# A change to a kernel

A Trainium2 kernel in raw Bass. Each change is traced through the code before it is run; then its result is given, and at the end why.

## The inputs

From the reference program:

~~~python
D_MODEL = 1024
BATCH = 1
SEQ = 512
DEPTH = 1
MEM_LEN = 256
HEAD_DIM = 64
CONV_CH = D_MODEL // 4
ATTN_HEADS = (3 * D_MODEL // 4) // HEAD_DIM
ATTN_WIDTH = ATTN_HEADS * HEAD_DIM
MIX_WIDTH = CONV_CH + ATTN_WIDTH
IN_WIDTH = 2 * CONV_CH + 3 * ATTN_WIDTH
CONV_KERNEL = 31
DILATED_BRANCHES = ((128, 1), (512, 4), (2048, 16))
ROPE_THETA = 10000.0
MEM_HEADS = 4
MEM_HEAD_DIM = D_MODEL // MEM_HEADS
N_GROUPS = 4
EXPERTS_PER_GROUP = 8
N_EXPERTS = N_GROUPS * EXPERTS_PER_GROUP
TOP_K = 2
EXPERT_FF = D_MODEL // 2
DISPATCH_BLOCK = 256
NORM_EPS = 1e-6
LN_EPS = 1e-5
N_HEADS_ATTN = 8
D_ATTN = N_HEADS_ATTN * HEAD_DIM
Q_BLOCK = 128
D_SSM = D_MODEL // 2
SSM_GROUP = 16
N_SSM_GROUPS = D_SSM // SSM_GROUP
SSM_STATE = 64
DT_MIN = 1e-3
DT_MAX = 1e-1
N_EXPERT_GROUPS = 4
N_EXPERTS_2 = N_EXPERT_GROUPS * EXPERTS_PER_GROUP
D_EXPERT = D_MODEL // 4
D_IN_PROJ = 3 * D_ATTN + N_HEADS_ATTN + D_SSM + 2 * D_MODEL
EPS = 1e-6
NEG_INF = -1e30
_drawn_inputs = setup_inputs
def setup_inputs(seed=0):
    out = dict(first_inputs(seed))
    for name, value in second_inputs(seed + 1).items():
        if name != "x":
            out[name + "_2"] = value
    return out
def setup_inputs(seed=0):
    import zlib
    import numpy as np
    out = dict(_drawn_inputs(seed))
    spreads = {}
    factors = {'xattn_norm_g': 4.065,
     'mem_norm_g': 3.891,
     'b_router': 5.224,
     'norm_mix_g_2': 3.472,
     'q_norm_g_2': 8.0,
     'k_norm_g_2': 6.496,
     'ssm_A_re_2': 64.0,
     'ssm_B_re_2': 3.155,
     'ssm_B_im_2': 3.254,
     'b_router_group_2': 28.421,
     'b_router_expert_2': 17.942,
     'b_group': 3.398,
     'norm_ffn_g_2': 5.241}
    for name, (base, spread) in spreads.items():
        noise = np.random.default_rng([zlib.crc32(name.encode()), seed]).standard_normal(out[name].shape)
        drawn = base * np.exp(spread * noise) if base else spread * noise
        out[name] = __import__('jax').numpy.asarray(drawn.astype(out[name].dtype))
    for name, factor in factors.items():
        out[name] = (out[name] * factor).astype(out[name].dtype)
    return out
~~~

## The kernel

This version passes the check below. Parts that the changes do not touch are left out, as marked.

~~~python
import math
from contextlib import ExitStack
import numpy as np
import concourse.bass as bass
from concourse import mybir
P = 128
F32 = mybir.dt.float32
I32 = mybir.dt.int32
ACT = mybir.ActivationFunctionType
ALU = mybir.AluOpType
AX = mybir.AxisListType.X
D = 1024
SEQ = 512
T = SEQ // P
KD = D // P
MEM = 256
MT = MEM // P
CONV = 256
TAPS = 31
HEADS = 12
AW = 768
IN1 = 2816
MEM_HEADS = 4
# ... lines 24 to 32 left out
SS = 16
NU = 4
CH = 64
STEPS = SEQ // CH
PAIR = 512
RING = 4
EXPERT_RING = 6
WORK = 12288
PLACES1 = 9
PLACES2 = 18
EPS = 1e-6
# ... lines 44 to 72 left out
def shared_semaphores():
    shared = {}
    total = {}
    for tag, tiles in (("n1", 4), ("n4", 2), ("nm", 4), ("n5", 0), ("n6", 0), ("n7", 0), ("n9", 0)):
        names = (("sumsq", tiles), ("var", 1), ("rstd", 1), ("xn", tiles), ("turned", KD))
# ... lines 78 to 84 stand in the diff
            names = (("sumsq", 2 * T), ("var", T), ("rstd", T), ("xn", T), ("turned", T))
# ... lines 86 to 106 left out
    shared["x5_norm"] = ("a1_norm", HEADS * T * 2 // 3)
# ... lines 108 to 116 stand in the diff
            base += n
# ... lines 118 to 123 left out
    for what, family, first, n in (("lt", "sp_exp", 3, T), ("lsum", "k_done", 4, T), ("rowtok", "sp_ang", 1, 1),
                                   ("planned", "sp_tab", 1, 1)):
# ... lines 126 to 154 left out
def build(nc, a, out):
    es = ExitStack()
    with es:
# ... lines 158 to 160 left out
        def S(name):
            name = RECYCLED.get(name, name)
            name = SHARED.get(name, (name, 0))[0]
            if name not in sems:
                sems[name] = es.enter_context(nc.semaphore(name))
            return sems[name]
        def since(name):
            return SHARED.get(name, (name, 0))[1]
        ps = es.enter_context(nc.psum_tensor("ps", [P, 8, 512], F32))
        ring = sb("ring", [P, EXPERT_RING, KD * 512])
        spare = ring[:, RING:EXPERT_RING, :].rearrange("p a n -> p (a n)")
        kept = sb("kept", [P, 3 * T * D])
        x = kept[:, 0:T * D].rearrange("p (t n) -> p t n", t=T)
        hT = kept[:, T * D:2 * T * D].rearrange("p (k n) -> p k n", k=KD)
        xn = kept[:, 2 * T * D:3 * T * D].rearrange("p (t n) -> p t n", t=T)
        work = sb("work", [P, WORK])
# ... lines 177 to 179 left out
        junk = sb("junk", [P, D])
        junk2 = spare[:, 0:D]
        st = sb("st", [P, 64])
        halves = sb("halves", [P, 16])
        def col(name, i=0, n=1, p0=0, p1=P):
            return cols[p0:p1, COLS[name][0] + i:COLS[name][0] + i + n]
# ... lines 186 to 200 left out
        stage_n = {"pe": 0, "act": 0, "dve": 0}
        chain_n = {"act": 0, "dve": 0, "pool": 0}
        def end_stage(name, eng):
# ... lines 204 to 209 stand in the diff
            chain_n[name] += 1
            ins.then_inc(S(f"{name}_chain"), 1)
            eng.wait_ge(S(f"{name}_chain"), since(f"{name}_chain") + chain_n[name])
        def accumulate(out_, pairs):
            for i, (l, r) in enumerate(pairs):
                last = nc.tensor.matmul(out_, l, r, start=i == 0, stop=i == len(pairs) - 1)
            return last
# ... lines 217 to 221 left out
        def dense(name, w, c0, c1):
            chunks.append((name, w, c0, c1))
# ... lines 224 to 232 stand in the diff
        for nm in ("g0", "g1", "t0", "h0", "t1", "h1"):
            chunks.append((nm, None, 0, 0))
        dense("glu", a["w_glu_2"][0], 0, 512)
        for nm, c0 in (("q", 0), ("k", 512), ("v", 1024)):
# ... lines 237 to 246 left out
        for i, (nm, w, c0, c1) in enumerate(chunks):
# ... lines 248 to 252 left out
        def weight(nm):
            _, _, slot, kt, w, _ = place[nm]
            return ring[:, slot, 0:kt * w].rearrange("p (k n) -> p k n", k=kt)
        def arrived(pe, nm):
            part, _, slot, _, _, count = place[nm]
            pe.wait_ge(S(f"w_landed{int(part)}_{slot}"), since(f"w_landed{int(part)}_{slot}") + count)
# ... lines 259 to 300 left out
        def norm_act(tag, src, width, tiles, dst, gain, at=0, eps=EPS):
# ... lines 302 to 306 left out
        def transposed_act(tag, dst, gain, n=KD):
# ... lines 308 to 310 left out
        def norm_dve(tag, src, width, tiles, mid, dst, gain, at=0, eps=EPS):
# ... lines 312 to 320 left out
        def transposed_dve(tag, dst, gain, n=KD):
# ... lines 322 to 324 left out
        def norm_pool(tag, tiles, at=0):
            nc.gpsimd.wait_ge(S(tag + "_var"), since(tag + "_var") + 1)
            nc.gpsimd.tensor_tensor(st[:, 16 + at:16 + at + tiles], st[:, 8 + at:8 + at + tiles],
                                    halves[:, 0:tiles], ALU.pow).then_inc(S(tag + "_rstd"), 1)
# ... lines 329 to 345 left out
        k1 = A1.take(6, SEQ)
# ... lines 347 to 362 left out
            def L(i):
                link("dve", dve, i)
# ... lines 365 to 400 left out
                        pe.sem_inc(S("w_used0"), 1)
# ... lines 402 to 412 left out
                pe.sem_inc(S("w_used0"), 1)
# ... lines 414 to 421 left out
        def stage1_act(act):
# ... lines 423 to 447 left out
            for g in range(24):
# ... lines 449 to 454 left out
                elif g < 16:
# ... lines 456 to 461 left out
                    nc.scalar.copy(raw(f), ps[:, g % 6, :]).then_inc(S("raw_ready"), 1)
                    act.wait_ge(S("raw_ready"), f + 1)
                    act.sem_inc(S("g1_out"), 1)
# ... lines 465 to 476 stand in the diff
                                             ACT.Sigmoid).then_inc(S("ln_sig"), 1)
            end_stage("act", act)
        def stage1_dve(dve):
            def L(i):
                link("dve", dve, i)
            L(dve.memset(halves[:, :], -0.5))
            dve.sem_inc(S("halves_set"), 1)
# ... lines 484 to 563 left out
            dve.tensor_scalar(st[:, 32:36], st[:, 24:28], 1.0 / CONV, LN_EPS, ALU.mult, ALU.add).then_inc(S("ln_var"), 1)
            dve.wait_ge(S("ln_rstd"), 1)
# ... lines 566 to 571 stand in the diff
            L(dve.tensor_reduce(st[:, 24:28], jv, AX, ALU.add))
            dve.tensor_scalar(st[:, 32:36], st[:, 24:28], 1.0 / CONV, EPS, ALU.mult, ALU.add).then_inc(S("ln_var"), 1)
# ... lines 574 to 576 left out
        HEAD_SCALE = 0.125
        def ROT(f):
            return f + 1
        def stage1_pool(pool):
# ... lines 581 to 586 left out
            for f in range(12):
                pool.wait_ge(S("rot_c_ready"), f + 1)
                pool.wait_ge(S("swap_used"), f + 1)
                if f == 5:
                    pool.wait_ge(S("zeroed"), 16 * (STEPS - 1))
                dst = q1[:, f, :] if f < 6 else k1[:, f - 6, :]
                nc.gpsimd.tensor_tensor(dst, rot_c(f), rot_s(f), ALU.add).then_inc(S("rotated"), 1)
                pool.wait_ge(S("rotated"), ROT(f))
# ... lines 595 to 600 stand in the diff
        pr1 = lambda i: (junk2 if i % 4 < 2 else work[:, WORK - D:WORK])[:, (i % 2) * 512:(i % 2) * 512 + 512]
        pT1 = lambda hp: (spare[:, 2048:6144] if hp % 2 else kept[:, 2 * T * D:3 * T * D]).rearrange(
            "p (m c q) -> p m c q", m=2, c=4)
# ... lines 604 to 610 stand in the diff
# ... lines 611 to 614 left out
        def attn1_pe(pe):
# ... lines 616 to 621 left out
            def scores(i):
                if i >= 4:
                    pe.wait_ge(S("a1_masked"), since("a1_masked") + i - 2)
                for m in range(2):
                    h, t = head1(i + m)
                    r = slice(64 * m, 64 * m + 64)
                    nc.tensor.matmul(ps[:, (i + m) % 4, :], q1[r, h // 2, t * P:t * P + P], k1[r, h // 2, :],
                                     start=True, stop=True).then_inc(S("a1_scores"), 1)
# ... lines 630 to 642 stand in the diff
                j = i - 4
                if 0 <= j < N1:
# ... lines 645 to 653 left out
# ... lines 654 to 660 stand in the diff
                    pe.wait_ge(S("a1_pT"), since("a1_pT") + 8 * hp + 8)
                    if hp:
                        pe.wait_ge(S("a1_sq"), hp)
                        pe.wait_ge(S("a1_out"), since("a1_out") + hp)
                    for c in range(4):
                        for m in range(2):
                            last = nc.tensor.matmul(ps[64 * m:64 * m + 64, 6, :],
                                                    v1[:, c, (2 * hp + m) * 64:(2 * hp + m) * 64 + 64],
                                                    pT1(hp)[:, m, c, :], start=c == 0, stop=c == 3)
# ... lines 670 to 677 stand in the diff
            for i in range(N1 + 5):
                if i < N1:
# ... lines 680 to 684 left out
                    dve.tensor_tensor_reduce(out=sm(i), in0=ps[:, i % 4, :], in1=mask1[:, m0:m0 + SEQ], scale=-1.0,
                                             scalar=BIG, op0=ALU.add, op1=ALU.min,
                                             accum_out=nmax[:, i:i + 1]).then_inc(S("a1_masked"), 1)
# ... lines 688 to 692 left out
                if j >= 0:
                    hp, t, m = j // 8, j % 8 // 2, j % 2
                    dve.wait_ge(S("a1_turned"), since("a1_turned") + j + 1)
                    if hp >= 2 and j % 8 == 0:
# ... lines 697 to 715 stand in the diff
            dve.tensor_scalar(var1, var1, 1.0 / AW, EPS, ALU.mult, ALU.add).then_inc(S("nm_var"), 1)
            end_stage("dve", dve)
# ... lines 718 to 721 left out
        def attn1_act(act):
            for i in range(N1 + 8):
                if i < N1:
                    act.wait_ge(S("a1_masked"), since("a1_masked") + i + 1)
                    if i >= 4:
                        act.wait_ge(S("a1_turned"), since("a1_turned") + i - 3)
                    nc.scalar.activation(pr1(i), sm(i), ACT.Exp, bias=nmax[:, i:i + 1], scale=-1.0,
                                         accum_out=den[:, i:i + 1]).then_inc(S("a1_probs"), 1)
                j = i - 1
                if 0 <= j < N1 and by_act(j):
# ... lines 732 to 850 stand in the diff
            act.wait_ge(S("sp_ang"), 1)
            nc.scalar.activation(sc[:, 5:7, :], sc[:, 5:7, :], ACT.Sin).then_inc(S("sp_sin"), 1)
            act.wait_ge(S("sp_tab"), 1)
            nc.scalar.activation(tab_cs, tab_cs, ACT.Sin).then_inc(S("tab_sin"), 1)
        def s5_scalars_dve(dve):
            def L(i):
                link("dve", dve, i)
# ... lines 858 to 872 left out
            L(dve.tensor_tensor(v(9), v(7), v(8), ALU.subtract))
            full = [P, SS, CH]
# ... lines 875 to 881 stand in the diff
            for c in split_two_pi():
                L(dve.scalar_tensor_tensor(fl(ts), fl(turn), -c, fl(ts), ALU.mult, ALU.add))
# ... lines 884 to 926 left out
        def s5_matrices_pool(pool):
            done = [0]
            def op(ins):
                ins.then_inc(S("pool_chain"), 1)
                done[0] += 1
# ... lines 932 to 957 left out
            for u in range(8):
# ... lines 959 to 975 left out
# ... lines 976 to 994 stand in the diff
# ... lines 995 to 997 left out
                op(tt(G_tmp[:, 1], bi, aim, ALU.mult))
# ... lines 999 to 1011 stand in the diff
                for c in range(2):
                    pool.dma_start(Hq[:, :, c, :], by_quad(Hm)[:, q, :, 288 * c:288 * c + 256]).then_inc(S("hq_in"), 16)
            pool.wait_ge(S("ks_ready"), 8)
# ... lines 1015 to 1022 stand in the diff
# ... lines 1023 to 1041 left out
        def s5_kernel_dve(dve, q):
            dve.wait_ge(S("k_done"), q + 1)
            dve.tensor_copy(KS[:, q, 32:256], ps[:, 7, 32:256]).then_inc(S("ks_ready"), 1)
# ... lines 1045 to 1047 left out
        XSCALE = (D // MEM_HEADS) ** -0.5
        def xattn_pe(pe):
            pe.wait_ge(S("n5_hd"), since("n5_hd") + T)
# ... lines 1051 to 1056 stand in the diff
                    last.then_inc(S("q5_sum"), 1)
                pe.wait_ge(S("q5_sum"), since("q5_sum") + 4 * (c + 1))
                pe.sem_inc(S("w_used0"), 1)
            end_stage("pe", pe)
            for i in range(NX + 2):
                if i < NX:
# ... lines 1063 to 1069 stand in the diff
                    h = j // T
                    pe.wait_ge(S("x5_pT"), since("x5_pT") + j + 1)
# ... lines 1072 to 1078 stand in the diff
                j = i - 1
                if 0 <= j < NX:
# ... lines 1081 to 1084 left out
                        last = nc.tensor.transpose(ps[:, 2 + j % 2, m * P:m * P + P], pr(j)[:, m * P:m * P + P], ident[:, :])
# ... lines 1086 to 1095 stand in the diff
                    s5_turned_act(act, i - 1)
                if i < NX:
# ... lines 1098 to 1100 left out
                    nc.scalar.activation(pr(i)[:, 0:MEM], ps[:, i % 2, 0:MEM], ACT.Exp, bias=nmax[:, i:i + 1], scale=-1.0,
                                         accum_out=den[:, i:i + 1]).then_inc(S("x5_probs"), 1)
                if i >= 2 and (i - 2) % T == T - 1:
                    h = (i - 2) // T
                    for e in range(2):
                        act.wait_ge(S("x5_pv"), since("x5_pv") + 2 * h + e + 1)
                        nc.scalar.copy(hT[:, 2 * h + e, :], ps[:, 4 + e, :]).then_inc(S("x5_out"), 1)
            for b in range(2):
# ... lines 1109 to 1114 stand in the diff
                if j >= 0:
# ... lines 1116 to 1119 left out
                    dve.tensor_copy(pxT(h)[:, :, t * P:t * P + P],
                                    ps[:, 2 + j % 2, 0:MEM].rearrange("p (m q) -> p m q", m=MT)).then_inc(S("x5_pT"), 1)
# ... lines 1122 to 1159 left out
        def resnorm_pe(r, n, src, names, part, m=None):
            def turn(t):
# ... lines 1162 to 1168 stand in the diff
                turn_rows(t).then_inc(S(f"{n}_turned"), 1)
# ... lines 1170 to 1181 left out
            def lsum(t):
# ... lines 1183 to 1185 left out
                else:
# ... lines 1187 to 1196 stand in the diff
                        if m and b and t >= 2 and k == 1:
# ... lines 1198 to 1203 left out
                pe.wait_ge(S(r + "_sum"), since(r + "_sum") + T * (b + 1))
# ... lines 1205 to 1211 stand in the diff
                lsum(3)
# ... lines 1213 to 1281 left out
        def resnorm_pool(n, t0=0, t1=T):
            for t in range(t0, t1):
                nc.gpsimd.wait_ge(S(f"{n}_var"), since(f"{n}_var") + t + 1)
                nc.gpsimd.tensor_tensor(st[:, 16 + t:17 + t], st[:, 12 + t:13 + t], halves[:, 0:1], ALU.pow).then_inc(
                    S(f"{n}_rstd"), 1)
        def resnorm_dve(r, n, gain, m=None):
            dve = nc.vector
            def L(i):
                link("dve", dve, i)
# ... lines 1291 to 1324 left out
            def L(i):
                link("dve", dve, i)
# ... lines 1327 to 1373 left out
            def L(i):
                link("dve", dve, i)
# ... lines 1376 to 1431 left out
            def L(i):
                link("dve", dve, i)
# ... lines 1434 to 1567 left out
        def up_matmuls(dst, xT, view, ff, k0=0, k1=KD):
# ... lines 1569 to 1888 left out
        def over_sp(sp, m, wa, wb, wc, ff):
            sp.wait_ge(S(f"planned{m}"), since(f"planned{m}") + 1)
            pairs = sp.value_load(n_blk[0:1, 0:1], min_val=0, max_val=NOV // 2)
            with sp.Fori(0, NOV // 2) as i:
                with sp.If(i < pairs):
# ... lines 1894 to 1902 left out
                    for p in range(2):
# ... lines 1904 to 1906 left out
# ... lines 1907 to 1913 stand in the diff
            work[:, at:at + int(np.prod(shape))])
        xn_flat = xn[:, :, :].rearrange("p t n -> p (t n)")
# ... lines 1916 to 1965 left out
            def L(i):
                link("dve", dve, i)
# ... lines 1968 to 2104 left out
            def op(ins):
                ins.then_inc(S("s5_rot"), 1)
                n[0] += 1
                return n[0]
# ... lines 2109 to 2153 left out
                        last = nc.tensor.matmul(ps[:, 4 + f, :], weight("glu")[:, k, f * P:f * P + P], gl_a[:, k, :],
                                                start=k == 0, stop=k == NU - 1)
# ... lines 2156 to 2168 left out
            def L(i):
                link("dve", dve, i)
# ... lines 2171 to 2283 left out
            def L(i):
                link("dve", dve, i)
# ... lines 2286 to 2515 left out
        def _(sp):
# ... lines 2517 to 2526 left out
            for b in range(2):
                sp.wait_ge(S(f"g_out{b}"), 16 * SS // 2)
                sp.wait_ge(S(f"h_out{b}"), 16 * SS // 4)
# ... lines 2530 to 2534 left out
        def _(pe):
            pe.wait_ge(S("id_in"), 32)
# ... lines 2537 to 2543 stand in the diff
# ... lines 2544 to 2559 left out
# ... lines 2560 to 2566 stand in the diff
# ... lines 2567 to 2580 left out
# ... lines 2581 to 2587 stand in the diff
# ... lines 2588 to 2694 left out
~~~

## The check

Each version is built for the chip and then run in the instruction-level simulator with its race detector on. The run must end, and the outputs must be finite and agree with the reference within bounds. A version can fail by a data race, a semaphore race, a deadlock, NaN or inf, wrong values, a read of memory that it has not written, or a refusal by the build. The simulator fills memory that was never written with NaN and refuses most reads of bytes that still belong to an earlier tile. The race detector takes semaphore waits and drains, with what follows from them, as order. Queue order serves between TensorE's matmuls and transposes, except in the row-tile case below; on another engine it does not order a compute instruction's write after an earlier compute instruction's read, whatever the distance. It also counts as data races, when nothing orders them, two engines on one PSUM bank and 32-partition quadrant, reads included; two matmuls from different row tiles of one tiling mode into one bank and quadrant; and two Pool instructions in which different Q7 cores both read or both write the same 16 partitions, the cores being counted from each operand's start partition. A wait on an engine's compute instruction covers its earlier compute instructions. Most reads of SBUF or PSUM bytes last written under another tensor's name are refused, padding included.

## Change 1, to the kernel above

~~~diff
--- before.py
+++ after.py
@@ -78,7 +78,7 @@
         if tag == "n1":
             names = (("sumsq", T), ("var", T), ("rstd", T), ("xn", T), ("turned", T))
         if tag == "n4":
-            names = (("sumsq", MT), ("var", 1), ("rstd", 1), ("xn", MT), ("turned", 4))
+            names = (("sumsq", MT), ("var", 1), ("rstd", 1), ("xn", MT), ("turned", MT))
         if tag == "nm":
             names = (("sumsq", 1), ("var", 1), ("rstd", 1), ("xn", T), ("turned", 2))
         if not tiles:
@@ -108,9 +108,9 @@
     shared["x5_max"] = ("a1_sq", HEADS // 2)
     for t in range(T):
         shared[f"xback_{t}"] = (f"x_tile_{t}", 16)
-    for family, tags in (("sum", (("g1", 24), ("m4", 12), ("r3", 8), ("q5", 8), ("r5", 8), ("u", 4), ("glu", 4),
+    for family, tags in (("sum", (("g1", 24), ("m4", 16), ("r3", 8), ("q5", 8), ("r5", 8), ("u", 4), ("glu", 4),
                                   ("fox", 12), ("mx", 32), ("r8", 8))),
-                         ("out", (("g1", 24), ("m4", 12), ("fox", 12)))):
+                         ("out", (("g1", 24), ("m4", 22), ("fox", 12)))):
         base = 0
         for tag, n in tags:
             shared[f"{tag}_{family}"] = (f"dense_{family}", base)
@@ -204,6 +204,9 @@
             stage_n[name] += 1
             eng.drain().then_inc(S("stage_done"), 1)
             eng.wait_ge(S("stage_done"), 3 * stage_n[name])
+        def pass_stage(name, eng):
+            stage_n[name] += 1
+            eng.drain().then_inc(S("stage_done"), 1)
         def after_stage(eng, n):
             eng.wait_ge(S("stage_done"), 3 * n)
         def link(name, eng, ins):
@@ -224,9 +227,9 @@
         w_in = a["w_in"][0]
         for c in range(6):
             dense(f"in{c}", w_in, 512 * c, min(512 * c + 512, IN1))
-        for nm in ("w_xk", "w_xv", "w_out", "w_xq", "w_xo"):
-            for c in range(2):
-                dense(f"{nm}{c}", a[nm][0], 512 * c, 512 * c + 512)
+        for nm, c in (("w_xk", 0), ("w_xk", 1), ("w_xv", 0), ("w_out", 0), ("w_out", 1), ("w_xv", 1),
+                      ("w_xq", 0), ("w_xq", 1), ("w_xo", 0), ("w_xo", 1)):
+            dense(f"{nm}{c}", a[nm][0], 512 * c, 512 * c + 512)
         n_first = len(chunks)
         w2i = a["w_in_2"][0]
         dense("u", w2i, 1544, 2056)
@@ -465,12 +468,21 @@
                 else:
                     t, c = (g - 16) % T, (g - 16) // T
                     w = 512 if c == 0 else 256
+                    if g == 18:
+                        act.wait_ge(S("swap_used"), 12)
+                        act.dma_start(memx, a["mem"][0].rearrange("(t p) n -> p t n", p=P)).then_inc(S("mem_in"), 16)
                     nc.scalar.copy(v1[:, t, c * 512:c * 512 + w], ps[:, g % 6, 0:w]).then_inc(S("g1_out"), 1)
                     if g == 17:
                         act.wait_ge(S("conv_turned"), 1)
                         for i in range(2):
                             nc.scalar.copy(ctok[:, 2 * i:2 * i + 2, :],
                                            ps[:, 6 + i, :].rearrange("p (t n) -> p t n", t=2)).then_inc(S("ctok_in"), 1)
+                    if g == 19:
+                        act.wait_ge(S("mem_in"), 16)
+                        for t in range(MT):
+                            nc.scalar.activation(junk[:, :], memx[:, t, :], ACT.Square, accum_out=st[:, t:t + 1]).then_inc(
+                                S("n4_sumsq"), 1)
+                            act.wait_ge(S("n4_sumsq"), since("n4_sumsq") + t + 1)
                     if g == 20:
                         act.wait_ge(S("ln_done"), 1)
                         nc.scalar.activation(junk2[:, 0:1024], ctok[:, :, :].rearrange("p t n -> p (t n)"),
@@ -566,6 +578,11 @@
             L(dve.tensor_tensor(ctok[:, :, :], ctok[:, :, :], bc(st[:, 36:40]), ALU.mult))
             L(dve.tensor_tensor(ctok[:, :, :], ctok[:, :, :], rb("ln_g"), ALU.mult))
             dve.tensor_tensor(ctok[:, :, :], ctok[:, :, :], rb("ln_b"), ALU.add).then_inc(S("ln_done"), 1)
+            dve.wait_ge(S("n4_sumsq"), since("n4_sumsq") + MT)
+            dve.tensor_scalar(st[:, 8:8 + MT], st[:, 0:MT], 1.0 / D, EPS, ALU.mult, ALU.add).then_inc(S("n4_var"), 1)
+            dve.wait_ge(S("n4_rstd"), since("n4_rstd") + 1)
+            for t in range(MT):
+                dve.tensor_scalar(memx[:, t, :], memx[:, t, :], st[:, 16 + t:17 + t], None, ALU.mult).then_inc(S("n4_xn"), 1)
             dve.wait_ge(S("ln_sig"), 1)
             L(dve.tensor_tensor(ctok[:, :, :], ctok[:, :, :], jv, ALU.mult))
             L(dve.tensor_tensor(jv, ctok[:, :, :], ctok[:, :, :], ALU.mult))
@@ -595,6 +612,8 @@
             for i in range(2):
                 pool.wait_ge(S("ln_var"), i + 1)
                 nc.gpsimd.tensor_tensor(st[:, 36:40], st[:, 32:36], halves[:, 0:T], ALU.pow).then_inc(S("ln_rstd"), 1)
+                if i == 0:
+                    norm_pool("n4", MT)
         N1 = HEADS * T
         sm = lambda i: junk[:, (i % 2) * 512:(i % 2) * 512 + 512]
         pr = lambda i: junk2[:, (i % 2) * 512:(i % 2) * 512 + 512]
@@ -604,7 +623,35 @@
         sq1 = lambda hp: spare[:, 7168 + 512 * (hp % 2):7680 + 512 * (hp % 2)]
         var1, rstd1, sd1 = st[:, 56:60], st[:, 60:64], st[:, 24:28]
         memx = work[:, 9216:11264].rearrange("p (m n) -> p m n", m=MT)
-        memT = work[:, 4096:6144].rearrange("p (k n) -> p k n", k=KD)
+        memT = work[:, 9216:11264].rearrange("p (m k n) -> p m k n", m=MT, k=KD)
+        def kv(u):
+            at = (6144, 3072)[u // 2 % 2] + 512 * (u // 4) + 256 * (u % 2)
+            return work[:, at:at + 256]
+        kx = lambda f: kv(f)
+        vx = lambda m, f: kv(8 + 2 * (f // 2) + m)[:, P * (f % 2):P * (f % 2) + P]
+        def kv_products(u, dst, k0, k1):
+            for k in range(k0, k1):
+                if u < 8:
+                    last = nc.tensor.matmul(dst.rearrange("p (m n) -> p m n", m=MT),
+                                            weight(f"w_xk{u // 4}")[:, k, u % 4 * P:u % 4 * P + P], memT[:, :, k, :],
+                                            start=k == 0, stop=k == KD - 1)
+                else:
+                    c4, m = divmod(u - 8, MT)
+                    last = nc.tensor.matmul(dst, memT[:, m, k, :],
+                                            weight(f"w_xv{c4 // 2}")[:, k, c4 % 2 * 256:c4 % 2 * 256 + 256],
+                                            start=k == 0, stop=k == KD - 1)
+            if k1 == KD:
+                last.then_inc(S("m4_sum"), 1)
+        def kv_weights(pe, u):
+            if u:
+                pe.wait_ge(S("m4_sum"), since("m4_sum") + u)
+                pe.sem_inc(S("w_used0"), 1)
+            arrived(pe, ("w_xk0", "w_xk1", "w_xv0", "w_xv1")[u // 4])
+        def keep_kv(act, u, src):
+            act.wait_ge(S("m4_sum"), since("m4_sum") + u + 1)
+            nc.scalar.copy(kv(u), src).then_inc(S("m4_out"), 1)
+        KV_IN_LOOP = 13
+        loop_bank = ps[:, 7, 256:512]
         nmax = sb("nmax", [P, 64])
         den = sb("den", [P, 64])
         rden = sb("rden", [P, 64])
@@ -630,13 +677,21 @@
             def memory_turned():
                 for t in range(MT):
                     pe.wait_ge(S("n4_xn"), since("n4_xn") + t + 1)
-                pe.wait_ge(S("a1_masked"), since("a1_masked") + N1)
-                for k in range(KD):
-                    for t in range(MT):
-                        last = nc.tensor.transpose(ps[:, k // 2, (k % 2) * MEM + t * P:(k % 2) * MEM + t * P + P],
+                    for k in range(KD):
+                        last = nc.tensor.transpose(ps[:, 4 + 2 * t + k // 4, (k % 4) * P:(k % 4) * P + P],
                                                    memx[:, t, k * P:k * P + P], ident[:, :])
-                    if k % 2:
-                        last.then_inc(S("n4_turned"), 1)
+                    last.then_inc(S("n4_turned"), 1)
+            def projection(i):
+                u, q = divmod(i - 3, 4)
+                if u == KV_IN_LOOP - 1:
+                    k0, k1 = 4 * q, 4 * q + 4
+                else:
+                    k0, k1 = 2 * q, 2 * q + 2
+                if q == 0:
+                    pe.wait_ge(S("m4_out"), since("m4_out") + 4 + u)
+                    if u % 4 == 0:
+                        kv_weights(pe, u)
+                kv_products(u, loop_bank, k0, k1)
             pe.wait_ge(S("rotated"), ROT(11))
             scores(0)
             for i in range(N1 + 6):
@@ -654,7 +709,7 @@
                     last.then_inc(S("a1_turned"), 1)
                 if i % 2 == 0 and i + 2 < N1:
                     scores(i + 2)
-                if i == N1 + 4:
+                if i == 0:
                     memory_turned()
                 if i >= 13 and (i - 13) % 8 == 0:
                     hp = (i - 13) // 8
@@ -670,8 +725,14 @@
                     last.then_inc(S("a1_pv"), 1)
                 if i >= 18 and (i - 18) % 8 == 0:
                     sums((i - 18) // 8)
+                if 3 <= i < 3 + 4 * KV_IN_LOOP - 2:
+                    projection(i)
+            pe.wait_ge(S("a1_masked"), since("a1_masked") + N1)
+            kv_products(KV_IN_LOOP, ps[:, 3, 0:256], 0, KD)
+            pe.wait_ge(S("m4_out"), since("m4_out") + 4 + KV_IN_LOOP)
             sums(5).then_inc(S("nm_sumsq"), 1)
-            end_stage("pe", pe)
+            pass_stage("pe", pe)
+            pe.wait_ge(S("a1_out"), since("a1_out") + HEADS // 2)
         def attn1_dve(dve):
             def L(i):
                 link("dve", dve, i)
@@ -697,19 +758,13 @@
                         dve.wait_ge(S("a1_pv"), since("a1_pv") + hp - 1)
                     dve.tensor_copy(pT1(hp)[:, m, :, t * P:t * P + P],
                                     ps[:, 4 + j % 2, :].rearrange("p (c q) -> p c q", c=4)).then_inc(S("a1_pT"), 1)
-                if i == 24:
-                    dve.wait_ge(S("n4_sumsq"), since("n4_sumsq") + MT)
-                    dve.tensor_scalar(st[:, 8:8 + MT], st[:, 0:MT], 1.0 / D, EPS, ALU.mult, ALU.add).then_inc(
-                        S("n4_var"), 1)
-                if i in (32, 36):
-                    t = (i - 32) // 4
-                    dve.wait_ge(S("n4_rstd"), since("n4_rstd") + 1)
-                    dve.tensor_scalar(memx[:, t, :], memx[:, t, :], st[:, 16 + t:17 + t], None, ALU.mult).then_inc(
-                        S("n4_xn"), 1)
-            for b in (1, 3):
-                dve.wait_ge(S("n4_turned"), since("n4_turned") + b + 1)
-                dve.tensor_tensor(memT[:, 2 * b:2 * b + 2, :], ps[:, b, :].rearrange("p (k n) -> p k n", k=2),
-                                  col("mem_g", 2 * b, 2).unsqueeze(2).to_broadcast([P, 2, MEM]), ALU.mult)
+                if i == 3:
+                    for b in (5, 6, 7):
+                        t, k = (b - 4) // 2, b % 2 * 4
+                        dve.wait_ge(S("n4_turned"), since("n4_turned") + t + 1)
+                        dve.tensor_tensor(memT[:, t, k:k + 4, :], ps[:, b, :].rearrange("p (k n) -> p k n", k=4),
+                                          col("mem_g", k, 4).unsqueeze(2).to_broadcast([P, 4, P]), ALU.mult).then_inc(
+                            S("m4_out"), 1)
             dve.wait_ge(S("nm_sumsq"), since("nm_sumsq") + 1)
             L(dve.tensor_reduce(var1.unsqueeze(2), ps[:, 7, 0:8 * T].rearrange("p (t n) -> p t n", t=T)[:, :, 0:HEADS // 2], AX,
                                 ALU.add))
@@ -732,119 +787,79 @@
                     act.wait_ge(S("a1_rden"), since("a1_rden") + j + 1)
                     nc.scalar.activation(pr1(j), pr1(j), ACT.Identity, scale=rden[:, j:j + 1]).then_inc(
                         S("a1_norm_act"), 1)
-                if i in (10, 11):
-                    t = i - 10
-                    if t == 0:
-                        act.wait_ge(S("mem_in"), 16)
-                    nc.scalar.activation(hT[:, 2 * t:2 * t + 2, :].rearrange("p a n -> p (a n)"), memx[:, t, :], ACT.Square,
-                                         accum_out=st[:, t:t + 1]).then_inc(S("n4_sumsq"), 1)
-                if i == 12:
-                    act.wait_ge(S("n4_sumsq"), since("n4_sumsq") + MT)
+                if i == 1:
+                    act.wait_ge(S("n4_turned"), since("n4_turned") + 1)
+                    for k in range(4):
+                        last = nc.scalar.activation(memT[:, 0, k, :], ps[:, 4, k * P:k * P + P], ACT.Identity,
+                                                    scale=col("mem_g", k))
+                    last.then_inc(S("m4_out"), 1)
+                if i >= 8 and i % 4 == 0 and (i - 8) // 4 < KV_IN_LOOP - 1:
+                    keep_kv(act, (i - 8) // 4, loop_bank)
+                if i == N1 + 6:
+                    keep_kv(act, KV_IN_LOOP - 1, loop_bank)
                 if i >= 15 and (i - 15) % 8 == 0:
                     hp = (i - 15) // 8
                     act.wait_ge(S("a1_pv"), since("a1_pv") + hp + 1)
                     nc.scalar.activation(sq1(hp), ps[:, 6, :], ACT.Square).then_inc(S("a1_sq"), 1)
                     nc.scalar.activation(hT[:, 2 + hp, :], ps[:, 6, :], ACT.Identity, scale=col("attn_out_g", hp)).then_inc(
                         S("a1_out"), 1)
-                if i == N1 + 6:
-                    for b in (0, 2):
-                        act.wait_ge(S("n4_turned"), since("n4_turned") + b + 1)
-                        for k in (2 * b, 2 * b + 1):
-                            nc.scalar.activation(memT[:, k, :], ps[:, b, (k % 2) * MEM:(k % 2) * MEM + MEM], ACT.Identity,
-                                                 scale=col("mem_g", k))
+            keep_kv(act, KV_IN_LOOP, ps[:, 3, 0:256])
+            nc.scalar.activation(sc[:, 0, :], col("log_dt", 0, SS), ACT.Exp).then_inc(S("sp_exp"), 1)
             end_stage("act", act)
         def attn1_pool(pool):
             for j in range(N1):
                 if not by_act(j):
                     pool.wait_ge(S("a1_rden"), since("a1_rden") + j + 1)
                     nc.gpsimd.tensor_scalar(pr1(j), pr1(j), rden[:, j:j + 1], None, ALU.mult).then_inc(S("a1_norm"), 1)
-                if j == 26:
-                    norm_pool("n4", MT)
             pool.wait_ge(S("nm_var"), since("nm_var") + 1)
             nc.gpsimd.tensor_tensor(rstd1, var1, halves[:, 0:T], ALU.pow).then_inc(S("nm_rstd"), 1)
         def conv_mix_pe(pe):
             for t in range(T):
                 pe.wait_ge(S("nm_xn"), since("nm_xn") + t + 1)
             for k in range(2):
-                pe.wait_ge(S("m4_out"), since("m4_out") + 5 + k)
                 for t in range(T):
                     last = nc.tensor.transpose(ps[:, 4 + k, t * P:t * P + P], ctok[:, t, k * P:k * P + P], ident[:, :])
                 last.then_inc(S("nm_turned"), 1)
         def conv_mix_act(act):
             for k in range(2):
                 act.wait_ge(S("nm_turned"), since("nm_turned") + k + 1)
-                nc.scalar.activation(hT[:, k, :], ps[:, 4 + k, :], ACT.Identity, scale=col("conv_out_g", k))
-        kx = work[:, 6144:8192].rearrange("p (k n) -> p k n", k=KD)
-        vx = work[:, 8192:10240].rearrange("p (m n) -> p m n", m=MT)
+                nc.scalar.activation(hT[:, k, :], ps[:, 4 + k, :], ACT.Identity, scale=col("conv_out_g", k)).then_inc(
+                    S("m4_out"), 1)
         A5 = Area(kx_end := 5 * 2048)
         pxT = lambda h: (work[:, 0:1024] if h % 2 else big1[:, 0:1024]).rearrange("p (m q) -> p m q", m=MT)
-        qx = work[:, 0:4096].rearrange("p (k n) -> p k n", k=KD)
-        def mem_pe(pe):
-            for c in range(2):
-                arrived(pe, f"w_xk{c}")
-                for i in range(4):
-                    f = 4 * c + i
-                    last = accumulate(ps[:, f, 0:MEM], [(weight(f"w_xk{c}")[:, k, i * P:i * P + P], memT[:, k, :])
-                                                        for k in range(KD)])
-                    last.then_inc(S("m4_sum"), 1)
-                pe.wait_ge(S("m4_sum"), since("m4_sum") + 4 * (c + 1))
-                pe.sem_inc(S("w_used0"), 1)
-            conv_mix_pe(pe)
-            for c in range(2):
-                arrived(pe, f"w_xv{c}")
-                for t in range(MT):
-                    g = 8 + 2 * c + t
-                    pe.wait_ge(S("m4_out"), since("m4_out") + g - 7)
-                    last = accumulate(ps[:, g - 8, :], [(memT[:, k, t * P:t * P + P], weight(f"w_xv{c}")[:, k, :])
-                                                        for k in range(KD)])
-                    last.then_inc(S("m4_sum"), 1)
-                pe.wait_ge(S("m4_sum"), since("m4_sum") + 8 + 2 * (c + 1))
-                pe.sem_inc(S("w_used0"), 1)
-            end_stage("pe", pe)
+        qx = lambda f: work[:, 512 * f:512 * f + 512] if f < 2 else work[:, 8192 + 512 * f:8704 + 512 * f]
         def mem_act(act):
+            conv_mix_act(act)
             s5_scalars_act(act)
-            for g in range(12):
-                act.wait_ge(S("m4_sum"), since("m4_sum") + g + 1)
-                if g < 8:
-                    nc.scalar.copy(kx[:, g, :], ps[:, g, 0:MEM]).then_inc(S("m4_out"), 1)
-                    if g == 7:
-                        conv_mix_act(act)
-                else:
-                    c, t = (g - 8) // 2, g % 2
-                    nc.scalar.copy(vx[:, t, c * 512:c * 512 + 512], ps[:, g - 8, :]).then_inc(S("m4_out"), 1)
-            end_stage("act", act)
         zeros = work[:, WORK - D:WORK]
-        def mem_dve(dve):
-            s5_scalars_dve(dve)
-            end_stage("dve", dve)
         Gm = nc.dram_tensor("ssm_g", [P, SS * PAIR], F32).ap()
         Hm = nc.dram_tensor("ssm_h", [P, SS, 2 * 288], F32).ap()
         Tm = nc.dram_tensor("ssm_t", [4, P, 4, 2, 256], F32).ap()
         Km = nc.dram_tensor("ssm_tabs", [P, 3 * SS * CH], F32).ap()
-        small = work[:, 10240:12288]
-        raw_bc = small[:, 0:1024]
+        small = work[:, 8192:9216]
+        raw_bc = work[:, 5120:6144]
         B_bar = raw_bc[:, 0:512].rearrange("p (c i n) -> p c i n", c=2, n=16)
         C_raw = raw_bc[:, 512:1024].rearrange("p (c i n) -> p c i n", c=2, n=16)
-        sc = small[:, 1024:1344].rearrange("p (a b) -> p a b", b=SS)
-        pw = small[:, 1344:1632].rearrange("p (c e b) -> p c e b", c=2, b=SS)
-        nim = small[:, 1632:1776].rearrange("p (e b) -> p e b", b=SS)
-        prv = small[:, 1776:2032].rearrange("p (c e b) -> p c e b", c=2, b=SS)
+        sc = small[:, 0:320].rearrange("p (a b) -> p a b", b=SS)
+        pw = small[:, 320:608].rearrange("p (c e b) -> p c e b", c=2, b=SS)
+        nim = small[:, 608:752].rearrange("p (e b) -> p e b", b=SS)
+        prv = small[:, 752:1008].rearrange("p (c e b) -> p c e b", c=2, b=SS)
         tab_cs = work[:, 0:2 * SS * CH].rearrange("p (a s n) -> p a s n", a=2, n=CH)
         tab_r = junk2[:, :].rearrange("p (s n) -> p s n", n=CH)
         by_quad = lambda v: v.rearrange("p (f q) n -> p q f n", q=4)
         B_mask = spare[:, 7168:8192].rearrange("p (c i h n) -> p c i h n", c=2, i=SS, h=2)
         H_buf = spare[:, 3072:5376].rearrange("p (a f c e h n) -> p a f c e h n", a=2, f=2, c=2, e=9, h=2)
         H_tmp = spare[:, 5376:6528].rearrange("p (a f e n) -> p a f e n", a=4, f=2, e=9)
-        G_tmp = work[:, 4096:5120].rearrange("p (a f e n) -> p a f e n", a=4, f=2, e=8)
+        G_tmp = work[:, 2048:3072].rearrange("p (a f e n) -> p a f e n", a=4, f=2, e=8)
+        G_tmp_late = work[:, 1024:2048].rearrange("p (a f e n) -> p a f e n", a=4, f=2, e=8)
         B_tmp = spare[:, 5376:6400].rearrange("p (a i n) -> p a i n", a=4, n=16)
-        Hq = work[:, 4096:6144].rearrange("p (f c n) -> p f c n", f=4, c=2)
-        KS = work[:, 10240:11264].rearrange("p (q n) -> p q n", q=4)
+        Hq = work[:, 1024:3072].rearrange("p (f c n) -> p f c n", f=4, c=2)
+        KS = work[:, 5120:6144].rearrange("p (q n) -> p q n", q=4)
         def G_of(n):
             return spare[:, 3072 + PAIR * n:3072 + PAIR * (n + 1)] if n < 8 else xn_flat[:, PAIR * (n - 8):PAIR * (n - 7)]
         def pair_of(n):
             return n // 4 + 4 * (n % 4)
         def s5_scalars_act(act):
-            nc.scalar.activation(sc[:, 0, :], col("log_dt", 0, SS), ACT.Exp).then_inc(S("sp_exp"), 1)
             act.wait_ge(S("sp_ra"), 1)
             nc.scalar.activation(sc[:, 3, :], sc[:, 1, :], ACT.Exp).then_inc(S("sp_exp"), 1)
             nc.scalar.activation(sc[:, 15, :], sc[:, 1, :], ACT.Exp, scale=float(STEPS)).then_inc(S("sp_exp"), 1)
@@ -875,7 +890,7 @@
             chunk = row("iota_chunk").unsqueeze(1).to_broadcast(full)
             fl = lambda w: w.rearrange("p a b -> p (a b)")
             tc, ts = tab_cs[:, 0], tab_cs[:, 1]
-            turn = junk[:, :].rearrange("p (s n) -> p s n", n=CH)
+            turn = work[:, 2048:3072].rearrange("p (s n) -> p s n", n=CH)
             L(dve.tensor_tensor(ts, v(8).unsqueeze(2).to_broadcast(full), chunk, ALU.mult))
             L(dve.tensor_scalar(fl(turn), fl(ts), 1.0 / TWO_PI, ROUND, ALU.mult, ALU.add))
             L(dve.tensor_scalar(fl(turn), fl(turn), -ROUND, None, ALU.add))
@@ -976,19 +991,15 @@
                 pool.dma_start(by_quad(Hm)[:, Q, f0:f0 + 2, :],
                                spare[:, 3072 + 1152 * (u % 2):4224 + 1152 * (u % 2)].rearrange("p (f n) -> p f n", f=2)
                                ).then_inc(S(f"h_out{u % 2}"), 16)
-            resnorm_pool("n5", 0, 1)
+                if 1 <= u < T:
+                    resnorm_pool("n5", u - 1, u)
+                if u == T - 1:
+                    resnorm_pool("n5", T - 1, T)
             for b in range(2):
                 pool.wait_ge(S(f"h_out{b}"), 16 * 4)
-            pool.wait_ge(S("m4_sum"), since("m4_sum") + 12)
-            for u in range(8):
+            for u in range(4):
                 Q, f0 = u // 2, 2 * (u % 2)
-                if 1 <= u < T:
-                    resnorm_pool("n5", u, u + 1)
-                if u < 4:
-                    op(nc.gpsimd.memset(spare[:, 3072 + 1024 * u:4096 + 1024 * u], 0.0))
-                if u == 4:
-                    pool.wait_ge(S("n5_turned"), since("n5_turned") + T)
-                    op(nc.gpsimd.memset(xn_flat, 0.0))
+                op(nc.gpsimd.memset(spare[:, 3072 + 1024 * u:4096 + 1024 * u], 0.0))
                 sh = [P, 2, 8, 16]
                 br, bi = (by_quad(B_bar[:, c])[:, Q, f0:f0 + 2, :].unsqueeze(2).to_broadcast(sh) for c in range(2))
                 are, aim = (prv[:, c].rearrange("p e (f q) -> p q f e", q=4)[:, Q, f0:f0 + 2, :].unsqueeze(3).to_broadcast(sh)
@@ -999,13 +1010,14 @@
                 op(tt(G_tmp[:, 2], br, aim, ALU.mult))
                 op(tt(G_tmp[:, 3], bi, are, ALU.mult))
                 settle()
-                area = (spare[:, 3072:7168] if u < 4 else xn_flat)[:, 1024 * (u % 4):1024 * (u % 4) + 1024].rearrange(
-                    "p (f c e h n) -> p f c e h n", f=2, c=2, e=8, h=2)
+                area = spare[:, 3072 + 1024 * u:4096 + 1024 * u].rearrange("p (f c e h n) -> p f c e h n", f=2, c=2, e=8, h=2)
                 for h, r in enumerate(halves):
                     op(tt(area[r, :, 0, :, h, :], G_tmp[r, 0], G_tmp[r, 1], ALU.subtract))
                     op(tt(area[r, :, 1, :, h, :], G_tmp[r, 2], G_tmp[r, 3], ALU.add))
                 settle()
                 pool.sem_inc(S("g_ready"), 1)
+            pool.wait_ge(S("g_late"), 4)
+            pool.wait_ge(S("tab_out"), 32)
             for q in range(4):
                 if q:
                     pool.wait_ge(S("k_done"), q)
@@ -1015,8 +1027,34 @@
             pool.wait_ge(S("zeroed"), 16 * (STEPS - 1))
             for s in range(STEPS):
                 pool.dma_start(Tm[s // 2, :, :, s % 2, 32 * s:256], KS[:, :, 0:256 - 32 * s]).then_inc(S("t_out"), 16)
+        def s5_late_dve(dve):
+            def L(i):
+                link("dve", dve, i)
+            tt = dve.tensor_tensor
+            dve.wait_ge(S("tab_out"), 32)
+            dve.wait_ge(S("pool_chain"), since("pool_chain") + 8)
+            dve.wait_ge(S("n5_turned"), since("n5_turned") + T)
+            L(dve.memset(xn_flat, 0.0))
+            for u in range(4, 8):
+                Q, f0 = u // 2, 2 * (u % 2)
+                sh = [P, 2, 8, 16]
+                br, bi = (by_quad(B_bar[:, c])[:, Q, f0:f0 + 2, :].unsqueeze(2).to_broadcast(sh) for c in range(2))
+                are, aim = (prv[:, c].rearrange("p e (f q) -> p q f e", q=4)[:, Q, f0:f0 + 2, :].unsqueeze(3).to_broadcast(sh)
+                            for c in range(2))
+                L(tt(G_tmp_late[:, 0], br, are, ALU.mult))
+                L(tt(G_tmp_late[:, 1], bi, aim, ALU.mult))
+                L(tt(G_tmp_late[:, 2], br, aim, ALU.mult))
+                L(tt(G_tmp_late[:, 3], bi, are, ALU.mult))
+                area = xn_flat[:, 1024 * (u - 4):1024 * (u - 3)].rearrange("p (f c e h n) -> p f c e h n", f=2, c=2, e=8, h=2)
+                for h, r in enumerate((slice(0, 64), slice(64, P))):
+                    L(tt(area[r, :, 0, :, h, :], G_tmp_late[r, 0], G_tmp_late[r, 1], ALU.subtract))
+                    L(tt(area[r, :, 1, :, h, :], G_tmp_late[r, 2], G_tmp_late[r, 3], ALU.add))
+                dve.sem_inc(S("g_late"), 1)
         def s5_turn_pe(pe, n):
-            pe.wait_ge(S("g_ready"), n // 2 + 1)
+            if n < 8:
+                pe.wait_ge(S("g_ready"), n // 2 + 1)
+            else:
+                pe.wait_ge(S("g_late"), n // 2 - 3)
             if n:
                 pe.wait_ge(S("gt_out"), n)
             for b in range(4):
@@ -1051,6 +1089,8 @@
             pe.wait_ge(S("n5_ha"), since("n5_ha") + T)
             for c in range(2):
                 arrived(pe, f"w_xq{c}")
+                if c == 1:
+                    pe.wait_ge(S("m4_out"), since("m4_out") + 22)
                 for i in range(4):
                     last = accumulate(ps[:, 4 * c + i, :], [(weight(f"w_xq{c}")[:, k, i * P:i * P + P], hT[:, k, :])
                                                             for k in range(KD)])
@@ -1063,7 +1103,7 @@
                     h, t = i // T, i % T
                     if i >= 2:
                         pe.wait_ge(S("x5_probs"), since("x5_probs") + i - 1)
-                    accumulate(ps[:, i % 2, 0:MEM], [(qx[:, 2 * h + e, t * P:t * P + P], kx[:, 2 * h + e, :])
+                    accumulate(ps[:, i % 2, 0:MEM], [(qx(2 * h + e)[:, t * P:t * P + P], kx(2 * h + e))
                                                      for e in range(2)]).then_inc(S("x5_scores"), 1)
                 j = i - 2
                 if j >= 0 and j % T == T - 1:
@@ -1072,7 +1112,7 @@
                     for e in range(2):
                         if h >= 1:
                             pe.wait_ge(S("x5_out"), since("x5_out") + 2 * h - 1 + e)
-                        accumulate(ps[:, 4 + e, :], [(vx[:, m, (2 * h + e) * P:(2 * h + e + 1) * P], pxT(h)[:, m, :])
+                        accumulate(ps[:, 4 + e, :], [(vx(m, 2 * h + e), pxT(h)[:, m, :])
                                                      for m in range(MT)]).then_inc(S("x5_pv"), 1)
                 if i < NX:
                     s5_turn_pe(pe, i)
@@ -1086,10 +1126,12 @@
                     last.then_inc(S("x5_turned"), 1)
             end_stage("pe", pe)
         def xattn_act(act):
+            for u in (KV_IN_LOOP + 1, KV_IN_LOOP + 2):
+                keep_kv(act, u, ps[:, 4 + u % 2, 0:256])
             act.wait_ge(S("tab_out"), 32)
             for f in range(KD):
                 act.wait_ge(S("q5_sum"), since("q5_sum") + f + 1)
-                nc.scalar.mul(qx[:, f, :], ps[:, f, :], -XSCALE)
+                nc.scalar.mul(qx(f), ps[:, f, :], -XSCALE)
             end_stage("act", act)
             for i in range(NX + 2):
                 if 1 <= i <= NX:
@@ -1109,6 +1151,7 @@
                 act.wait_ge(S(f"g_out{b}"), 16 * SS // 2)
             end_stage("act", act)
         def xattn_dve(dve):
+            s5_late_dve(dve)
             end_stage("dve", dve)
             for i in range(NX + 2):
                 j = i - 2
@@ -1162,7 +1205,7 @@
                 if t >= 2:
                     pe.wait_ge(S(f"{n}_hd"), since(f"{n}_hd") + t - 1)
                     pe.wait_ge(S(f"{n}_ha"), since(f"{n}_ha") + t - 1)
-                if t == 3:
+                if t == 3 and r != "r3":
                     keep_busy(2, 2)
                 pe.wait_ge(S(f"{n}_xn"), since(f"{n}_xn") + t + 1)
                 pe.wait_ge(S(f"{n}_xa"), since(f"{n}_xa") + t + 1)
@@ -1187,10 +1230,28 @@
                     pe.wait_ge(S(f"onehot{m}"), since(f"onehot{m}") + t - 1)
                 nc.tensor.matmul(logit_tile(t), LT[:, t % 2, :], col("sum36", 0, NG + NE), start=True,
                                  stop=True).then_inc(S(f"lsum{m}"), 1)
+            def attention_first(nm):
+                for ks in (range(2, KD), range(2)):
+                    for t in range(T):
+                        if ks[0] and t == 2:
+                            conv_mix_pe(pe)
+                        if ks[0] and t == 3:
+                            pe.wait_ge(S("m4_out"), since("m4_out") + 5 + KV_IN_LOOP)
+                        if ks[0] == 0 and t == 0:
+                            pe.wait_ge(S("m4_out"), since("m4_out") + 7 + KV_IN_LOOP)
+                        for k in ks:
+                            last = nc.tensor.matmul(ps[:, t, :], src(k)[:, t * P:t * P + P], weight(nm)[:, k, :],
+                                                    start=k == 2, stop=k == 1)
+                        if ks[0] == 0:
+                            last.then_inc(S("r3_sum"), 1)
             pe = nc.tensor
             for b, nm in enumerate(names):
                 arrived(pe, nm)
+                if r == "r3" and b == 0:
+                    attention_first(nm)
                 for t in range(T):
+                    if r == "r3" and b == 0:
+                        break
                     for k in range(KD):
                         last = nc.tensor.matmul(ps[:, b * T + t, :], src(k)[:, t * P:t * P + P], weight(nm)[:, k, :],
                                                 start=k == 0, stop=k == KD - 1)
@@ -1205,7 +1266,14 @@
                 pe.sem_inc(S(f"w_used{part}"), 1)
             if m:
                 logits(2)
+            if r == "r3":
+                pe.wait_ge(S("n5_added"), since("n5_added") + T + 2)
+                for u in (KV_IN_LOOP + 1, KV_IN_LOOP + 2):
+                    kv_products(u, ps[:, 4 + u % 2, 0:256], 0, KD)
             turn(3)
+            if r == "r3":
+                pe.wait_ge(S("m4_sum"), since("m4_sum") + 16)
+                pe.sem_inc(S("w_used0"), 1)
             if m:
                 lsum(2)
                 logits(3)
@@ -1907,7 +1975,7 @@
                         sp.dma_start(unit_target(ff, "d", at),
                                      wc[0, bass.ds(es[p], 1)].rearrange("o (h i c) n -> i (o h) (c n)", h=2, c=ff // 2 // P)
                                      ).then_inc(S(f"over{m}_down_{p}"), 16)
-        STAGES_TO_MOE1 = 1 + 1 + 1 + 2
+        STAGES_TO_MOE1 = 1 + 1 + 2
         sp_ = lambda at, *shape: (lambda v: v if len(shape) == 1 else v.rearrange("p (a b) -> p a b", a=shape[0]))(
             spare[:, at:at + int(np.prod(shape))])
         wk_ = lambda at, *shape: (lambda v: v if len(shape) == 1 else v.rearrange("p (a b) -> p a b", a=shape[0]))(
@@ -2537,7 +2605,6 @@
             stage1_pe(pe)
             pe.wait_ge(S("par_in"), 16 * 5)
             attn1_pe(pe)
-            mem_pe(pe)
             resnorm_pe("r3", "n5", lambda k: hT[:, k, :], ["w_out0", "w_out1"], 0)
             xattn_pe(pe)
             resnorm_pe("r5", "n6", lambda k: hT[:, k, :], ["w_xo0", "w_xo1"], 0, 6)
@@ -2560,7 +2627,6 @@
         @block.scalar
         def _(act):
             stage1_act(act)
-            act.dma_start(memx, a["mem"][0].rearrange("(t p) n -> p t n", p=P)).then_inc(S("mem_in"), 16)
             attn1_act(act)
             mem_act(act)
             resnorm_act("r3", "n5", "xattn_g")
@@ -2581,7 +2647,7 @@
         def _(dve):
             stage1_dve(dve)
             attn1_dve(dve)
-            mem_dve(dve)
+            s5_scalars_dve(dve)
             resnorm_dve("r3", "n5", "xattn_g")
             xattn_dve(dve)
             resnorm_dve("r5", "n6", "moe_g", 6)
~~~

### Trace

1. Hunks in order.
- Semaphores: `n4` turned 4→`MT`=2; `m4` sum 12→16 and out 12→22.
- `pass_stage` is added: a drain with an increment and no wait.
- Weight chunks are reordered to xk0, xk1, xv0, out0, out1, xv1, xq, xo.
- Stage 1 Act loads `memx` at g=18 and squares it into `junk` at g=19. DVE does `n4_var` and `n4_xn` after `ln_done`; Pool does `norm_pool("n4")` after the first `ln_rstd`.
- `memT` moves onto the bytes of `memx` (work 9216:11264). `kv(u)` and `kv_products` are new. `loop_bank` is bank 7, columns 256:512.
- `attn1_pe` turns the memory at i=0 into banks 4..7, and runs `projection(i)` for 3 ≤ i < 53.
- `attn1_act` and `attn1_dve` evacuate the turned memory; Act calls `keep_kv` at i=8, 12, ...
- The mem stage is removed, `STAGES_TO_MOE1` goes 5→4, the S5 scratch moves, and `s5_late_dve` and `g_late` are new.
- `resnorm_pe` gains `attention_first` and units 14 and 15 in banks 4 and 5.

2. Do the `m4` totals match the increments? `m4_sum`: `kv_products` increments once for each u=0..15, so 16. `m4_out`: one from Act at i=1, three from DVE for b=5,6,7, sixteen from `keep_kv`, two from `conv_mix_act`, so 22. Both equal the tables.

3. Can stage 1 stall on n4? Act waits for `mem_in` at g=19 and for `ln_done` only at g=20. DVE increments `ln_done` before it waits for `n4_sumsq`. Pool serves `n4_var` between the two `ln_var` waits. DVE then waits for `ln_sig`, which Act gives at g=20. No cycle is printed here. Which bytes of `junk` and work 9216:11264 the left-out stage 1 lines still use cannot be checked.

4. Memory turn. PE i=0 issues `scores(2)`, then transposes t=0 into banks 4 and 5 and t=1 into banks 6 and 7. Act at i=1 waits for `n4_turned` 1, reads bank 4 and writes `memT[:, 0, 0:4]` over `memx[:, 0]`, whose eight transposes that count covers. DVE at i=3 handles bank 5 (t=0, k=4), bank 6 (t=1, k=0) and bank 7 (t=1, k=4). DVE i=3 needs score 3, already issued at PE i=0. PE i=3 gives `divmod(0, 4)` = (0, 0) and waits for `m4_out` base+4, which is exactly these four increments. The wait also precedes the first probability transpose into bank 4 at PE i=4.

5. Does unit 0 get copied in time for unit 1? Unit 0 runs at PE i=3,4,5,6 with k=0..7, and `m4_sum` reaches base+1 after i=6. PE i=7 has `divmod(4, 4)` = (1, 0), so q=0 and `pe.wait_ge(S("m4_out"), since("m4_out") + 4 + u)` asks for base+5. The four increments of step 4 are spent. The fifth is `keep_kv(0)`.

6. Where is `keep_kv(0)` on Act? `if i >= 8 and i % 4 == 0 and (i - 8) // 4 < KV_IN_LOOP - 1` first holds at i=8, so it sits in Act iteration 8. That iteration begins with `act.wait_ge(S("a1_masked"), since("a1_masked") + i + 1)`, base+9, and, since i ≥ 4, `act.wait_ge(S("a1_turned"), since("a1_turned") + i - 3)`, base+5. Both come before `keep_kv` in program order.

7. Can `a1_masked` reach 9? `scores(i + 2)` at PE i=6 issues scores 8 and 9, waiting for masked 6, since `scores(8)` asks for base+8-2. DVE masks score 8 afterwards. Its turned wait carries j+1 for a trailing j; how far j trails is in left-out lines, but this wait is not the deciding one.

8. Can `a1_turned` reach 5 while PE stands in iteration 7? On PE, `j = i - 4`, `if 0 <= j < N1:`, and the block ends with `last.then_inc(S("a1_turned"), 1)`. At PE i=4,5,6,7 it turns j=0,1,2,3, giving 4. The fifth comes from j=4 at PE i=8. `projection(7)` stands at the end of PE iteration 7, ahead of it.

9. Is there another source for either count? The DVE wait `a1_turned` base+j+1 confirms one increment per j. Act's reuse of `pr1` with period 4 agrees: probability 8 overwrites the buffer of probability 4, so it needs transpose 4. The only other `m4_out` increments printed are later `keep_kv` calls and `conv_mix_act`, all behind Act's loop position. `g1_out` shares the semaphore but is the 24 already in the base: one for each g of `range(24)`.

10. The cycle is closed: PE (i=7) waits for Act's copy of unit 0; Act (i=8) waits for PE's transpose of j=4, which PE would issue at i=8. Semaphore waits on each engine's queue stand in program order, so nothing moves past them. No timing alters this.

11. Bank 7 deserves a second look. `sums` runs at i=18, 26, ..., where i-3 = 15, 23, ..., so q=3, between the k=0..5 and k=6,7 parts of a projection into the same bank. A `start=True` there would clear the whole bank's written bits, as the Trainium skill's PSUM page states, and the last two products would overwrite the partial sum. The flags of `sums` are in left-out lines, so this stays open, and i=18 lies beyond the stall.

12. Remaining places. `w_used0` increments follow the new chunk order: xk0 at u=4, xk1 at u=8, xv0 at u=12, out0, out1, then xv1 after `turn(3)`. Four dense slots put xv1 where xk1 was, freed at u=8, before its arrival at u=12. In `attention_first`, base+18 covers the bank 3 copy of unit 13 and base+20 both conv copies. `pass_stage` cannot let PE count a stage twice early, because `resnorm_pe` needs the other engines' norm results first. Units 14 and 15 in banks 4 and 5 wait for `n5_added` T+2.

13. Weighing: the PE/Act cycle at PE i=7 and Act i=8 is certain on every schedule and comes before the possible loss of partial sums in bank 7. The forecast is that the kernel stops early in the first attention, with PE and Act waiting on each other.

Verdict before the run: it deadlocks (chance of passing: 5 in 100).

### Result

The version deadlocked.

~~~text
DeadlockException: Deadlock detected!
simulate(): machine quiescent with 30 timeline(s) still parked — deadlock:
  core 0 I-1091: parked on SemWait { wait: SyncWait { sync_type: semaphore, id: 160, ant_name: Some("dense_out"), wait_mode: sem_ge_imm, wait_value: Some(29), wait_reg: None }, receive_overhead_ns: 29 }
  core 0 I-11792: parked on SemWait { wait: SyncWait { sync_type: semaphore, id: 227, ant_name: Some("attn_rden"), wait_mode: sem_ge_imm, wait_value: Some(10), wait_reg: None }, receive_overhead_ns: 35 }
[cut]
~~~

## Trying a fix

Step 10 found it: `dense_out` 29 is PE's `m4_out` wait, base 24 plus 5. `attn_rden` 10 is likely Pool, starved; the rest is cut. `keep_kv` must run one Act iteration earlier. Step 11's likely loss is mended too: `sums` moves between units.

~~~diff
--- before.py
+++ after.py
@@ -690,4 +690,6 @@
                 if q == 0:
                     pe.wait_ge(S("m4_out"), since("m4_out") + 4 + u)
+                    if i >= 19 and (i - 19) % 8 == 0:
+                        sums((i - 19) // 8)
                     if u % 4 == 0:
                         kv_weights(pe, u)
@@ -724,6 +726,4 @@
                                                     pT1(hp)[:, m, c, :], start=c == 0, stop=c == 3)
                     last.then_inc(S("a1_pv"), 1)
-                if i >= 18 and (i - 18) % 8 == 0:
-                    sums((i - 18) // 8)
                 if 3 <= i < 3 + 4 * KV_IN_LOOP - 2:
                     projection(i)
@@ -794,6 +794,6 @@
                                                     scale=col("mem_g", k))
                     last.then_inc(S("m4_out"), 1)
-                if i >= 8 and i % 4 == 0 and (i - 8) // 4 < KV_IN_LOOP - 1:
-                    keep_kv(act, (i - 8) // 4, loop_bank)
+                if i >= 7 and i % 4 == 3 and (i - 7) // 4 < KV_IN_LOOP - 1:
+                    keep_kv(act, (i - 7) // 4, loop_bank)
                 if i == N1 + 6:
                     keep_kv(act, KV_IN_LOOP - 1, loop_bank)
~~~

Act iteration 7+4u asks for 4u+4 transposes, and PE issues the last in iteration 4u+7 ahead of `projection`, so the cycle opens. `sums(0..4)` now run at 19, 27, 35, 43, 51, after the copy of the previous unit and before the next start, so they neither clear an open group nor meet Act in bank 7. The left-out buffer layout and the moved S5 scratch may still hide a fault. Chance of passing: 66 in 100.

The patched version deadlocked.

~~~text
DeadlockException: Deadlock detected!
simulate(): machine quiescent with 13 timeline(s) still parked — deadlock:
  Core 0: PE waits for an instruction of its own.
  The program has branches, so an instruction said to be still to come may never run.
  Core 0: PE is stuck at I-1682 (EventSemaphore, just before kernel.py:1256): dense_sum (Sem159) is 42 and must be >= 44. PE I-1691 (Matmult, kernel.py:1256) would add 1, but comes 8 instructions after this wait, on the same engine; 81 more instructions would add to it.
  Core 0: ACT is stuck at I-7799 (EventSemaphore, just before kernel.py:1318): attn_masked (Sem166) is 50 and must be >= 51. DVE I-9731 (TensorScalarPtr, kernel.py:1366) would add 1, but DVE is stuck at i
~~~

### A second try, on top of the first

The first fault is gone: PE has left the attention and stands in `resnorm_pe`. A second one, hidden by it, shows. PE waits for `dense_sum` 44 and finds 42. The table `("m4", 16), ("r3", 8)` puts `r3_sum` at 24 + 16 = 40, so the wait `since(r + "_sum") + T * (b + 1)` asks 44. Yet units 14 and 15 are multiplied after both `r3` chunks, so only 24 + 14 + 4 = 42 increments precede it. The change's `m4` count set this off. ACT's `attn_masked` 51 likely follows; the message is cut there. The same order would let `keep_kv` pass 39 and 40 on `r3` counts. The table must follow the order of increments: 14, then 8, then 2 under a name of their own, with both waits on those two moved.

~~~diff
--- before.py
+++ after.py
@@ -109,5 +109,5 @@
     for t in range(T):
         shared[f"xback_{t}"] = (f"x_tile_{t}", 16)
-    for family, tags in (("sum", (("g1", 24), ("m4", 16), ("r3", 8), ("q5", 8), ("r5", 8), ("u", 4), ("glu", 4),
+    for family, tags in (("sum", (("g1", 24), ("m4", 14), ("r3", 8), ("m4late", 2), ("q5", 8), ("r5", 8), ("u", 4), ("glu", 4),
                                   ("fox", 12), ("mx", 32), ("r8", 8))),
                          ("out", (("g1", 24), ("m4", 22), ("fox", 12)))):
@@ -649,5 +649,8 @@
             arrived(pe, ("w_xk0", "w_xk1", "w_xv0", "w_xv1")[u // 4])
         def keep_kv(act, u, src):
-            act.wait_ge(S("m4_sum"), since("m4_sum") + u + 1)
+            if u > KV_IN_LOOP:
+                act.wait_ge(S("m4late_sum"), since("m4late_sum") + u - KV_IN_LOOP)
+            else:
+                act.wait_ge(S("m4_sum"), since("m4_sum") + u + 1)
             nc.scalar.copy(kv(u), src).then_inc(S("m4_out"), 1)
         KV_IN_LOOP = 13
@@ -1273,5 +1276,5 @@
             turn(3)
             if r == "r3":
-                pe.wait_ge(S("m4_sum"), since("m4_sum") + 16)
+                pe.wait_ge(S("m4late_sum"), since("m4late_sum") + 2)
                 pe.sem_inc(S("w_used0"), 1)
             if m:
~~~

The bases become `r3` 38, `m4late` 46 and `q5` 48, the last unchanged, so every later user of `dense_sum` keeps its base. PE's wait asks 42, which is reached; units 14 and 15 bring 47 and 48, for which Act and PE now wait. The increments still come from `kv_products` on the same semaphore. What stays open is the left-out order behind `n5_added` T+2 for banks 4 and 5, and the moved S5 scratch. Chance of passing: 72 in 100.

The patched version passed the check.

The run confirms that both stalls are gone and that the counts 38, 46 and 48 hold; the patched version was not run on a chip. The patch cures the fault and keeps the projections in the loop. "`keep_kv` must run one Act iteration earlier" is too strong: moving PE's `m4_out` waits from unit 1 on, together with the products behind them, one iteration later would also open the cycle. Moving `sums` rests on a guess at left-out flags, and no run tested it alone.

## Why change 1 failed

The first rule comes from the code's own waits, in program order on each engine: a count asked for inside one pipelined iteration has to be posted without help from a later iteration of the asker. Before the change no `m4_out` wait stood in the attention loops; the memory products had a stage of their own after `end_stage`.

The second rule is for families on one counter: each base has to equal the increments that really come before that family. Before the change `mem_pe` posted all twelve of `m4_sum` ahead of `resnorm_pe`, so table order and issue order agreed.

A chip would hang too: the Trainium skill's page on debugging hangs lists unsatisfiable semaphore waits as a cause.

The trace in hindsight. Steps 5 to 10 decided the first stall, and they hold. Step 2 compared totals only: 16 `m4_sum` increments do equal the table, but two come after the eight of `r3_sum`, so it missed the later stall at 42 against 44. Step 11 rested on the left-out flags of `sums`. The runs do not settle it: the failing version never reached i=18, and the patched version calls `sums` at i=19, 27, 35, 43 and 51, when no unit is open in bank 7. Steps 3 and 7 also touched left-out lines, neither of them deciding.

To carry over. When work is slotted into software-pipelined loops of two engines, write down for each new wait the iteration that posts it and every wait standing before that post. On a counter shared by families, check the order of the increments as well as their totals.
